# A change to a kernel

A Trainium2 kernel in raw Bass. Each change is traced through the code before it is run; then its result is given, and at the end why.

## The inputs

From the reference program:

~~~python
D_MODEL = 1024
BATCH = 1
SEQ = 512
DEPTH = 2
P_DIM = 256
D_FF = 2816
ML_HEADS = 4
ML_QK_DIM = 64
ML_V_DIM = 128
ML_CHUNK = 64
SW_Q_HEADS = 8
SW_KV_HEADS = 2
SW_HEAD_DIM = 64
WINDOW = 128
REL_BUCKETS = 32
REL_MAX_DIST = 128
EPS = 1e-6
ML_QK_W = ML_HEADS * ML_QK_DIM
ML_V_W = ML_HEADS * ML_V_DIM
SW_Q_W = SW_Q_HEADS * SW_HEAD_DIM
SW_KV_W = SW_KV_HEADS * SW_HEAD_DIM
SPLITS = (ML_QK_W, ML_QK_W, ML_V_W, ML_V_W, ML_HEADS, ML_HEADS, SW_Q_W, SW_KV_W, SW_KV_W, D_MODEL, D_MODEL)
D_IN = 2 * ML_QK_W + 2 * ML_V_W + 2 * ML_HEADS + SW_Q_W + 2 * SW_KV_W + 2 * D_MODEL
CHUNK = 128
D_MIX = D_MODEL
GMLP_HEADS = 4
GMLP_HEAD_DIM = 64
GMLP_W = GMLP_HEADS * GMLP_HEAD_DIM
SSD_HEADS = 6
SSD_HEAD_DIM = 64
SSD_W = SSD_HEADS * SSD_HEAD_DIM
SSD_GROUPS = 2
SSD_STATE = 64
SSD_CONV = 4
SSD_XBC = SSD_W + 2 * SSD_GROUPS * SSD_STATE
MLA_HEADS = 6
MLA_NOPE = 64
MLA_ROPE = 32
MLA_V = 64
MLA_W = MLA_HEADS * MLA_V
MLA_Q_RANK = 384
MLA_KV_RANK = 256
ROPE_BASE = 10000.0
def setup_inputs(seed=0):
    out = dict(first_inputs(seed))
    for name, value in second_inputs(seed + 1).items():
        if name != "x":
            out[name + "_2"] = value
    return out
def setup_inputs(seed=0):
    import zlib
    import numpy as np
    out = dict(_drawn_inputs(seed))
    spreads = {}
    factors = {'b_igate': 64.0,
     'q_norm': 6.9,
     'k_norm': 5.016,
     'sinks': 8.0,
     'ple_norm': 3.348,
     'norm_mix_g_2': 3.145,
     'gmlp_v_norm_g_2': 8.0,
     'gmlp_b_s_2': 8.0,
     'ssd_conv_b_2': 3.773,
     'ssd_norm_g_2': 18.49,
     'mla_q_norm_g_2': 8.0,
     'mla_kv_norm_g_2': 8.0,
     'norm_mlp_g_2': 2.956,
     'final_norm_g_2': 7.833,
     'ssd_d_2': 8.0}
    for name, (base, spread) in spreads.items():
        noise = np.random.default_rng([zlib.crc32(name.encode()), seed]).standard_normal(out[name].shape)
        drawn = base * np.exp(spread * noise) if base else spread * noise
        out[name] = __import__('jax').numpy.asarray(drawn.astype(out[name].dtype))
    for name, factor in factors.items():
        out[name] = (out[name] * factor).astype(out[name].dtype)
    return out
~~~

## The kernel

This version passes the check below. Parts that the changes do not touch are left out, as marked.

~~~python
from contextlib import ExitStack
import concourse.bass as bass
from concourse import mybir
F32 = mybir.dt.float32
F32R = mybir.dt.float32r
BF16 = mybir.dt.bfloat16
ALU = mybir.AluOpType
ACT = mybir.ActivationFunctionType
AX = mybir.AxisListType
P = 128
S = 512
D = 1024
KT = D // P
NT = S // P
EPS = 1e-6
# ... lines 16 to 30 left out
SSD_H = 6
MLA_H = 6
MLA_D = 96
DT_COL = 1536
CQ_COL = 1542
# ... lines 36 to 46 left out
S2_IN, S2_QB, S2_KVB, S2_OUT, S2_MLP = 0, 18, 21, 24, 32
T2_IN, T2_QB, T2_KVB, T2_OUT, T2_MLP = 0, 18, 24, 31, 39
ORDER2 = [0, 1, 2, 3, 7, 8, 9, 10, 11, 12, 4, 5, 6, 13, 14, 15, 16, 17]
U_DT, U_Z, U_C = 9, 10, 13
R_FFN1, R_MIX, R_FFN2, R_PLE, R_MLOUT, R_QN, R_KN, R1 = 0, 8, 16, 24, 32, 36, 37, 38
Q_MIX, Q_MLP, Q_CQ, Q_CKV, Q_SSD, Q_GV, Q_CB, Q_CW, R2 = 0, 8, 16, 19, 21, 24, 26, 31, 51
C_IDENT, C_ROT, C_DUP0, C_DUP1, C_MQS, C_MSQ, C_TRI, C_BACK = [P * n for n in range(8)]
C_PICK = C_ROT
C_SEL = C_ROT + MLA_D
CONSTS = 8 * P
# ... lines 57 to 67 left out
def at(layer, per_layer, const, i=None, step=0):
    e = const if layer is None else layer * per_layer + const
    return e if i is None else e + i * step
def program(nc, a):
    ctx = ExitStack()
    with ctx:
        cursor = [16512]
        def place(name, shape, dt=F32, offset=None):
            size = 2 if dt == BF16 else 4
            for n in shape[1:]:
                size *= n
            if offset is None:
                offset = cursor[0]
                cursor[0] += (size + 31) // 32 * 32
            return nc.alloc_sbuf_tensor_at(name, shape, dt, offset=offset)
        def sem(name):
            return ctx.enter_context(nc.semaphore(name))
        p2 = place("p2", [P, 2 * R2 + KT])
        small = place("small", [P, 64])
        g_first = small[:, 48:48 + KT]
        d_skip_now = place("d_skip_now", [P, 3])
        dt_now = place("dt_now", [SSD_H, 2])
        b_gate_now = place("b_gate_now", [ML_H, 2])
        pick = place("pick", [P, SSD_H], F32R)
        sinks_now = place("sinks_now", [P, SW_H])
        p1 = place("p1", [P, 2 * R1])
        assert cursor[0] <= 9 * 2048, cursor[0]
        cursor[0] = 9 * 2048
        x_sb = place("x_sb", [P, KT, S])
        xh = place("xh", [P, KT, S], F32R)
        xl = place("xl", [P, KT, S], F32R)
        raw = [place(f"raw{n}", [P, SLAB]) for n in range(RAW_SLOTS)]
        wh = [place(f"wh{n}", [P, SLAB], F32R) for n in range(SPLIT_SLOTS)]
        wl = [place(f"wl{n}", [P, SLAB], F32R) for n in range(SPLIT_SLOTS)]
        tmp_all = place("tmp_all", [P, 4, S])
        tmp = [tmp_all[:, n, :] for n in range(4)]
        p_tok = tmp_all[:, 0:2, :].rearrange("p a (b c) -> p (a b) c", b=2)
        rstd = place("rstd", [P, S])
        rows_hl = place("rows_hl", [P, S], F32R, offset=cursor[0])
        acc = place("acc", [P, S])
        var = place("var", [P, S])
        const = place("const", [P, CONSTS])
        ones = place("ones", [P, P])
        union = cursor[0]
        gate_h = place("gate_h", [P, 2, KT, ML_H], F32R)
        gate_l = place("gate_l", [P, 2, KT, ML_H], F32R)
        gate_raw = place("gate_raw", [P, KT, 8])
        sel4 = place("sel4", [ML_H, P])
        mask16 = place("mask16", [P, 2, P], BF16, offset=union)
        a_col = place("a_col", [P, NT, SSD_H], offset=union + 1024)
        dt_col = place("dt_col", [P, NT, SSD_H], offset=union + 1024 + 96)
        c_col = place("c_col", [P, NT, ML_H])
        assert cursor[0] <= 63 * 2048 and union + 1280 <= cursor[0]
        cursor[0] = 63 * 2048
        bias_at = cursor[0]
        bias = place("bias", [P, SW_H, 2 * P])
        pth = place("pth", [P, 2, S], F32R, offset=bias_at)
        ptl = place("ptl", [P, 2, S], F32R, offset=bias_at + 4096)
        rope = place("rope", [P, S], offset=bias_at)
        region = cursor[0]
        assert region % 2048 == 0
        def at_kb(name, kb, shape, dt=F32):
            return place(name, shape, dt, offset=region + int(kb * 1024))
# ... lines 131 to 139 left out
        toep = place("toep", [P, TOEP], offset=bias_at)
# ... lines 141 to 149 left out
        ml_p = [at_kb(f"ml_p{h}", kb, [P, 1280]) for h, kb in enumerate((58, 63, 68, 8))]
        neg_md = [at_kb(f"neg_md{n}", 76 + 2 * n, [P, S]) for n in range(2)]
        gate = [at_kb(f"gate{n}", kb, [P, S])
                for n, kb in enumerate((80, 82, 84, 86, 44, 46, 48, 42, 58, 60, 62, 64, 66))] + tmp[0:3]
# ... lines 154 to 160 left out
        gate_sg = at_kb("gate_sg", 0, [P, KT, S])
        ple_sb = at_kb("ple_sb", 16, [P, S])
        proj2 = at_kb("proj2", 0, [P, 18, S])
        q96 = [at_kb(f"q96_{h}", kb, [MLA_D, S]) for h, kb in enumerate((72, 74, 4, 6, 8, 10))]
        k96 = at_kb("k96", 12, [MLA_D, MLA_H, S])
        conv = at_kb("conv", 36, [P, 5, S])
        xs_tok = at_kb("xs_tok", 46, [P, NT, 384])
        v_tok = at_kb("v_tok", 81, [P, NT, MLA_H, 65])
        o_tok = at_kb("o_tok", 46, [P, NT, 384])
        cqh = at_kb("cqh", 52, [P, 3, S], F32R)
        cql = at_kb("cql", 58, [P, 3, S], F32R)
        ckh = at_kb("ckh", 64, [P, 2, S], F32R)
        ckl = at_kb("ckl", 68, [P, 2, S], F32R)
        gv_sq = at_kb("gv_sq", 72, [P, 2, S])
        gv_tok = at_kb("gv_tok", 76, [P, NT, 2 * P])
# ... lines 176 to 184 stand in the diff
        swapped = [at_kb(f"swapped{n}", 28 + 2 * n, [P, S]) for n in range(2)]
        prob = at_kb("prob", 60, [P, 4, S])
        prob_t = at_kb("prob_t", 52, [P, 4, S])
        y_sb = [at_kb("y_sb0", 32, [P, 4, S]), at_kb("y_sb1", 76, [P, 4, S])]
        out_tok = at_kb("out_tok", 0, [P, NT, D])
        assert region + 88 * 1024 <= nc.sbuf_usable_end, (region + 88 * 1024, nc.sbuf_usable_end)
        ident = const[:, C_IDENT:C_IDENT + P]
        mask_qs = const[:, C_MQS:C_MQS + P]
        mask_sq = const[:, C_MSQ:C_MSQ + P]
        tri_st = const[:, C_TRI:C_TRI + P]
        bank = [ctx.enter_context(nc.psum_tensor(f"bank{n}", [P, S], F32)) for n in range(4)]
        mb = ctx.enter_context(nc.psum_tensor("mb", [P, 4, S], F32))
        B4, B5, B6, B7 = (mb[:, n, :] for n in range(4))
        scratch = nc.dram_tensor("toeplitz_rows", [SW_H, P, TOEP], F32, kind="Internal").ap()
        names = """split_done slab_used hi_ready tile_ready tile_evacuated setup_first setup_const setup_rows setup_rel
# ... lines 200 to 208 left out
            gm_psum gm_done conv_done conv_silu z_silu xs_turned xs_copied
            dt_pre dt_log dt_rows_done dcol_turned dcol_copied cb_ready cb_copied abc_ready abc_copied sw_ready
            sp_ready y_psum y_done y_squared y_ss y_inv y_rs y_bc y_bc_read y_scaled y_rounded ssd_done
            c_squared c_ss c_inv c_rs c_bc c_scaled c_split rope_landed small_landed acc_made rk_psum rot_done
# ... lines 213 to 219 left out
        def tiles_out(B, L, t, i=None, step=0):
            return at(L, B.tiles, B.base_tile + t + 1 + TILE_BANKS, i, step)
        def tiles_in(B, L, t, i=None, step=0):
# ... lines 223 to 229 left out
        def _(sp):
# ... lines 231 to 236 left out
            def cols(w, L, c0, width, i=None, step=0):
                c = c0 if i is None else i * step + c0
                sl = slice(c0, c0 + width) if i is None else bass.ds(c, width)
                return w[bass.ds(L, 1), :, sl].rearrange("l (k p) c -> p (l k) c", p=P)
            def rows2c(w, L, r0, c0, i=None, step=0):
                sl = slice(r0, r0 + 2 * P) if i is None else bass.ds(i * step + r0, 2 * P)
                return w[bass.ds(L, 1), sl, c0:c0 + S].rearrange("l (k p) c -> p (l k) c", p=P)
            sp.dma_start(ident, a["const_pack"][:, C_IDENT:C_IDENT + P]).then_inc(s.setup_first, 16)
# ... lines 245 to 263 left out
            with sp.Fori(0, 2) as L:
# ... lines 265 to 276 left out
                sp.dma_start(sinks_now[:], a["sinks"][bass.ds(L, 1), :].to_broadcast([P, SW_H])).then_inc(s.small_landed, 16)
# ... lines 278 to 296 left out
            with sp.Fori(0, 2) as L:
# ... lines 298 to 301 left out
                for u, tile in enumerate(ORDER2):
# ... lines 303 to 322 left out
                    else:
                        c0 = tile * P if tile < 12 else CQ_COL + (tile - 13) * P
# ... lines 325 to 363 left out
        def _(gp):
            gp.memset(ones[:], 1.0).then_inc(s.consts_ready, 1)
# ... lines 366 to 373 left out
            gp.tensor_copy(rel_wide[:], rel[:, :, None].to_broadcast([33, SW_H, TOEP_REP])).then_inc(s.consts_ready, 1)
# ... lines 375 to 384 left out
        def _(pe):
# ... lines 386 to 397 left out
            def unit(B, L, n, t, rh, rl, i=None, step=0, tstep=None, wait_k=None, width=P, kts=KT, c0=0, pitch=P,
# ... lines 399 to 420 left out
            def sum_squares(B, L, k):
                pe.wait_ge(s.ss_ready, half_no(B, L, k, 1))
                pe.matmul(B4, ones[:], acc[:], start=True, stop=True).then_inc(s.ss_psum, 1)
# ... lines 424 to 444 left out
            def picked(h):
                return pick[64:96 + SSD_H, h:h + 1].to_broadcast([32 + SSD_H, P])
# ... lines 447 to 465 left out
            turn(B4[:, 2 * R1 + 2 * R2:2 * R1 + 2 * R2 + KT], rows3[:], KT).then_inc(s.setup_t, 1)
# ... lines 467 to 507 left out
            def mlstm(L):
# ... lines 509 to 535 left out
                def minus_m(pair):
# ... lines 537 to 545 left out
                    else:
                        pe.matmul(B4, sel4[:], var[0:ML_H, :], start=True, stop=True).then_inc(s.bc_ready, 1)
# ... lines 548 to 612 left out
            def swa(L):
# ... lines 614 to 624 left out
                for h in range(ML_H):
                    rows = slice(32 * h, 32 * h + 32)
# ... lines 627 to 714 left out
            def ple(L):
# ... lines 716 to 735 left out
                for half in range(2):
                    for u in range(4):
# ... lines 738 to 748 left out
                        elif u == 3:
# ... lines 750 to 761 left out
            def more_in2(L, u):
                unit(Block2, L, S2_IN + u, T2_IN + u, xh, xl)
            def query_unit(L, h):
                unit(Block2, L, S2_QB + h // 2, T2_QB + h, cqh, cql, kts=3, c0=(h % 2) * P, pitch=2 * P,
                     new=h % 2 == 0)
            def gmlp(L):
                for u in range(4, 6):
                    more_in2(L, u)
                pe.wait_ge(s.gv_squared, at(L, 1, 1))
                pe.wait_ge(s.inv_var, norm_no(Block2, L, 0))
                for k in range(2):
                    last = pe.matmul(B4, ones[:], gv_sq[:, k, :], start=k == 0, stop=k == 1)
# ... lines 774 to 778 left out
                for u in range(6, 8):
                    more_in2(L, u)
                pe.wait_ge(s.gv_normed, at(L, 1, 1))
                for t in range(NT):
                    for k in range(2):
                        o = (t % 2) * 2 * P + k * P
                        last = turn(mb[:, 1 + t // 2, o:o + P], proj2[:, 2 + k, t * P:(t + 1) * P])
                last.then_inc(s.gv_turned, 1)
                for u in range(8, 10):
                    more_in2(L, u)
# ... lines 789 to 791 left out
                for k in range(2):
                    pe.matmul(mb[:, k, :], const[0:2, C_BACK:C_BACK + P], bs_now[:, k, None, :].to_broadcast([2, NT, P]),
# ... lines 794 to 798 left out
                            last = pe.matmul(out, gv_tok[:, c, h * 64:h * 64 + 64], ws_t[:, h, :], start=False,
                                             stop=c == NT - 1)
                last.then_inc(s.gm_psum, 1)
            def ssd(L):
                more_in2(L, U_Z)
                pe.wait_ge(s.conv_silu, at(L, 1, 1))
                pe.wait_ge(s.gm_done, at(L, 1, 1))
                for t in range(NT):
                    for k in range(3):
                        last = turn(mb[:, t, k * P:(k + 1) * P], conv[:, k, t * P:(t + 1) * P])
                last.then_inc(s.xs_turned, 1)
                more_in2(L, U_Z + 1)
                pe.wait_ge(s.dt_rows_done, at(L, 1, 1))
                pe.wait_ge(s.xs_copied, at(L, 1, 1))
                for t in range(NT):
# ... lines 814 to 874 stand in the diff
                for h in range(4, MLA_H):
                    query_unit(L, h)
                pe.wait_ge(s.y_squared, at(L, 1, 1))
                for half, k in ((0, 0), (64, 2)):
                    out = B7[half:half + 64, :]
                    pe.matmul(out, ones[:, 0:64], y_sq[:, k, :], start=True, stop=False)
                    last = pe.matmul(out, ones[half:half + 64, 0:64], y_sq[half:half + 64, 1, :], start=False, stop=True)
                last.then_inc(s.y_ss, 1)
                for i in range(3):
                    unit(B, L, S2_KVB, T2_KVB + i, ckh, ckl, kts=2, c0=i * P, pitch=3 * P, new=i == 0)
                pe.wait_ge(s.c_scaled, at(L, 1, 1))
                pe.wait_ge(s.acc_made, at(L, 1, 1))
                for t in range(NT):
                    last = pe.matmul(B4[:, t:t + 1], tmp[2][64:65, t * P:(t + 1) * P], ones[64:65, 0:1], start=True, stop=True)
                last.then_inc(s.rk_psum, 1)
                def values(part):
# ... lines 891 to 893 left out
                    for t in range(NT):
# ... lines 895 to 897 left out
                        for k in range(2):
                            c, tok = k * 192, slice(t * P, (t + 1) * P)
# ... lines 900 to 951 left out
                for g in range(2):
                    last = pe.matmul(mb[:, 2 + g, :], const[:, C_IDENT + 64 * g:C_IDENT + 64 * g + 1].to_broadcast([P, P]),
                                     tmp[0][:], start=True, stop=True)
# ... lines 955 to 1026 left out
            pe.wait_ge(s.tile_evacuated, tiles_out(Block2, 1, T2_MLP + 2 * (HALF2 + 8) - 1))
# ... lines 1028 to 1039 left out
        def _(act):
            def round_hi(B, L, n, i=None, step=0):
# ... lines 1042 to 1050 left out
                act.activation(wh[n % SPLIT_SLOTS][:], raw[n % RAW_SLOTS][:], ACT.Copy).then_inc(s.hi_ready, 1)
            def ahead(B, L, n, count, i=None, step=0):
                for k in range(count):
                    if n + k + AHEAD < B.slabs:
                        round_hi(B, L, n + k + AHEAD, i, step)
# ... lines 1056 to 1070 left out
            def ffn(L, k, n, t, silu0):
                norm(Block1, L, k, n)
                def pair(f, i=None):
                    act.wait_ge(s.tile_evacuated, tiles_out(Block1, L, t + 2 * f, i, 4))
                    act.activation(tmp[f % 2][:], tmp[f % 2][:], ACT.Silu).then_inc(s.silu_done, 1)
# ... lines 1076 to 1089 left out
            def mlstm(L):
# ... lines 1091 to 1101 left out
                act.activation(var[0:ML_H, :], ml_rows[7][:], ACT.Exp, scale=-1.0).then_inc(s.emt_done, 1)
# ... lines 1103 to 1118 left out
                for pair in range(2):
# ... lines 1120 to 1123 left out
                    for h in range(2 * pair, 2 * pair + 2):
                        act.wait_ge(s.head_done, at(L, ML_H, h + 1))
                        act.activation(tmp[h][:], mb[:, 2 + h % 2, :], ACT.Square).then_inc(s.num_sq, 1)
# ... lines 1127 to 1129 left out
                act.activation(acc[:], B5, ACT.Abs).then_inc(s.abs_done, 1)
                ahead(Block1, L, S_GATE + 5, 1)
            def swa(L):
# ... lines 1133 to 1139 left out
                act.activation(tmp[3][0:32, :], tmp[3][0:32, :], ACT.Sqrt).then_inc(s.qk_rs, 1)
                act.wait_ge(s.ml_bc_read, at(L, ML_H, ML_H))
                act.activation(hah[:], num_sb[:], ACT.Copy).then_inc(s.ha_rounded, 1)
                gates(L, 0)
                for b in range(8):
# ... lines 1145 to 1150 left out
                    act.activation(small[:, 16:20], small[:, 8:12], ACT.Exp).then_inc(s.ex_ready, 1)
# ... lines 1152 to 1166 left out
            def ple(L):
                after, La = (Block1, 1) if L == 0 else (Block2, 0)
                square_half(Block1, L, 3, 1)
                ahead(Block1, L, S_PLE, 1)
                act.wait_ge(s.tile_evacuated, tiles_out(Block1, L, T_FFN2 + 51))
                act.wait_ge(s.tile_ready, tiles_in(Block1, L, T_PLE))
                act.activation(ple_sb[:], bank[T_PLE % TILE_BANKS][:], ACT.Copy).then_inc(s.tile_evacuated, 1)
                ahead(Block1, L, S_PLE + 1, 1)
                act.wait_ge(s.inv_var, norm_no(Block1, L, 3))
                act.activation(rstd[:], var[:], ACT.Sqrt).then_inc(s.rstd_ready, 1)
                for j in range(KT):
                    if j < 3:
                        ahead(Block1, L, S_PLE + 2 + j, 1)
                    elif 4 <= j < 4 + AHEAD:
# ... lines 1181 to 1183 left out
                    if j == 3:
                        ahead(Block1, L, S_PLE + 5, 1)
                        square_half(Block1, L, Block1.norms, 0)
                        ahead(Block1, L, S_PLE + 6, 1)
# ... lines 1188 to 1207 left out
            act.dma_start(const[:, P:CONSTS], a["const_pack"][:, P:CONSTS]).then_inc(s.setup_const, 16)
            act.dma_start(sel4[:], a["sel4"]).then_inc(s.setup_const, 16)
            def copy_x(j):
                act.activation(x_sb[:, j, :], x_banks[j], ACT.Copy).then_inc(s.setup_copied, 1)
            x_banks = [b[:] for b in bank] + [B4, B5, B6, B7]
# ... lines 1213 to 1225 left out
            act.dma_start(scratch.rearrange("h (r e) c -> (h r) e c", e=SW_H), toep[:, None, :].to_broadcast([P, SW_H, TOEP]))\
               .then_inc(s.toep_out, 16)
            for L in range(2):
                ffn(L, 0, S_FFN1, T_FFN1, 0)
                norm(Block1, L, 1, S_IN)
                ahead(Block1, L, S_IN + 4, 8)
# ... lines 1232 to 1236 left out
            def gmlp(L):
                for u in range(4):
                    act.wait_ge(s.tile_evacuated, tiles_out(Block2, L, T2_IN + u))
                    act.activation(proj2[:, u, :], proj2[:, u, :], ACT.Gelu_apprx_tanh)
# ... lines 1241 to 1243 left out
                act.activation(gv_sq[:], proj2[:, 2:4, :], ACT.Square).then_inc(s.gv_squared, 1)
                ahead(Block2, L, S2_IN + 4, 2)
                act.wait_ge(s.gv_inv, at(L, 1, 1))
                act.activation(tmp[1][:], tmp[0][:], ACT.Sqrt).then_inc(s.gv_rs, 1)
                ahead(Block2, L, S2_IN + 6, 4)
            def ssd(L):
                act.wait_ge(s.conv_done, at(L, 1, 1))
                act.activation(conv[:], conv[:], ACT.Silu).then_inc(s.conv_silu, 1)
                ahead(Block2, L, S2_IN + U_Z, 1)
                act.wait_ge(s.dt_pre, at(L, 1, 1))
                act.activation(tmp[3][0:SSD_H, :], tmp[2][0:SSD_H, :], ACT.Abs)
                act.drain()
                act.activation(tmp[1][0:SSD_H, :], tmp[3][0:SSD_H, :], ACT.Exp, scale=-1.0)
                act.activation(small[0:SSD_H, 1:2], dt_now[:, 1:2], ACT.Exp)
                act.drain()
                act.activation(tmp[3][0:SSD_H, :], tmp[1][0:SSD_H, :], ACT.Ln, bias=1.0).then_inc(s.dt_log, 1)
                ahead(Block2, L, S2_IN + U_Z + 1, 1)
                def weights(h):
                    act.wait_ge(s.abc_copied, at(L, SSD_H, h + 1))
                    for j in range(NT):
# ... lines 1264 to 1279 stand in the diff
                    if h == 3:
                        act.wait_ge(s.tile_evacuated, tiles_out(Block2, L, T2_IN + U_C + 4))
                        act.activation(c_sq[:], proj2[:, 13:18, :], ACT.Square).then_inc(s.c_squared, 1)
                    ahead(Block2, L, S2_IN + U_C + 1 + h, 1)
                    if h == 4:
                        act.wait_ge(s.c_inv, at(L, 1, 1))
                        act.activation(tmp[2][:], tmp[2][:], ACT.Sqrt).then_inc(s.c_rs, 1)
                act.wait_ge(s.c_bc, at(L, 1, 1))
                act.activation(var[:], B5, ACT.Copy).then_inc(s.c_scaled, 1)
            def mla(L):
                act.wait_ge(s.y_done, at(L, 3, 3))
                act.activation(y_sq[:], conv[:, 0:3, :], ACT.Square).then_inc(s.y_squared, 1)
                ahead(Block2, L, S2_QB + 2, 1)
                act.wait_ge(s.rot_done, at(L, 2, 1))
                act.activation(k96[64:MLA_D, :, :], k_rot[64:MLA_D, None, :].to_broadcast([32, MLA_H, S]), ACT.Copy)\
                   .then_inc(s.key_rows, 1)
                act.wait_ge(s.y_inv, at(L, 1, 1))
                act.activation(tmp[0][:], tmp[0][:], ACT.Sqrt).then_inc(s.y_rs, 1)
                act.wait_ge(s.rk_psum, at(L, 1, 1))
                act.activation(small[:, 56:56 + NT], B4[:, 0:NT], ACT.Copy)
                act.activation(v_tok[:, :, :, 64], ones[:, 0:NT * MLA_H].rearrange("p (t h) -> p t h", t=NT), ACT.Copy)
                act.drain()
                for t in range(NT):
                    n = T2_KVB + 3 + t
                    act.wait_ge(s.tile_ready, tiles_in(Block2, L, n))
                    act.activation(v_tok[:, t, :, 0:64],
                                   bank[(Block2.base_tile + n) % TILE_BANKS][:, 0:6 * 64].rearrange("p (h c) -> p h c", h=MLA_H),
                                   ACT.Copy, scale=small[:, 56 + t:57 + t]).then_inc(s.tile_evacuated, 1)
                def copied(c):
                    n = c % NT
                    act.wait_ge(s.at_ready, at(L, 24, c + 1))
                    act.activation(prob_t[:, c % 4, 0:(n + 1) * P], mb[:, c % 2, 0:(n + 1) * P], ACT.Copy)\
                       .then_inc(s.at_copied, 1)
                for c in range(NT * MLA_H):
# ... lines 1314 to 1318 left out
                    act.activation(prob[:, c % 4, 0:w], bank[c % TILE_BANKS][:, 0:w], ACT.Exp,
# ... lines 1320 to 1322 left out
                    if c == 10:
                        act.wait_ge(s.y_scaled, at(L, 1, 1))
                        act.activation(xh[:, 2:5, :], tmp_all[:, 1:4, :], ACT.Copy).then_inc(s.y_rounded, 1)
                    if c in (4, 8, 12):
                        ahead(Block2, L, S2_KVB + c // 4 - 1, 1)
                copied(NT * MLA_H - 1)
            for L in range(2):
                B = Block2
# ... lines 1331 to 1333 left out
                norm(B, L, 0, S2_IN)
# ... lines 1335 to 1337 left out
                ahead(B, L, S2_OUT, 5)
                square_half(B, L, 1, 0)
                ahead(B, L, S2_OUT + 5, 3)
                norm(B, L, 1, S2_MLP)
                with act.Fori(1, 2 * FT2 // 4 - 2) as i:
                    ahead(B, L, S2_MLP, 4, i, 4)
                ahead(B, L, B2_SLABS - 8, 2)
                square_half(B, L, B.norms, 0)
                ahead(B, L, B2_SLABS - 6, 6)
            last_gain = lambda j: p2[:, 2 * R2 + j:2 * R2 + j + 1]
            for j in range(4):
                act.activation(y_sb[0][:, j, :], x_sb[:, j, :], ACT.Copy, scale=last_gain(j)).then_inc(s.fin_y, 1)
            act.wait_ge(s.ss_ready, half_no(Last, None, 0, 0))
            for j in range(4, KT):
                act.wait_ge(s.tile_evacuated, tiles_out(Block2, 1, T2_MLP + 2 * (HALF2 + 8) - KT + j))
                act.activation(tmp[j - 4][:], x_sb[:, j, :], ACT.Square).then_inc(s.fin_squared, 1)
                act.activation(y_sb[1][:, j - 4, :], x_sb[:, j, :], ACT.Copy, scale=last_gain(j)).then_inc(s.fin_y, 1)
# ... lines 1355 to 1357 left out
            for t in range(NT):
                act.wait_ge(s.fin_turned, NT + t + 1)
                act.activation(out_tok[:, t, S:2 * S], bank[t][:], ACT.Copy, scale=small[:, 4 + t:5 + t]).then_inc(s.fin_scaled, 1)
        @block.vector
        def _(dve):
# ... lines 1363 to 1366 left out
            def invert(out, sums, scale):
                dve.tensor_scalar(out, sums, scale, EPS, ALU.mult, ALU.add)
                dve.drain()
                return dve.reciprocal(out, out)
            def read_tile(B, L, t, out, scale, i=None, step=0, rows=(0, P), inc=1):
# ... lines 1372 to 1401 left out
            def norm(B, L, k, g):
# ... lines 1403 to 1411 left out
                invert(var[:], B4, 1.0 / D).then_inc(s.inv_var, 1)
# ... lines 1413 to 1415 left out
            def add_x(B, L, t, j, scale=1.0, inc=1):
                dve.wait_ge(s.tile_ready, tiles_in(B, L, t))
                dve.scalar_tensor_tensor(out=x_sb[:, j, :], in0=bank[(B.base_tile + t) % TILE_BANKS][:], scalar=scale,
                                         in1=x_sb[:, j, :], op0=ALU.mult, op1=ALU.add).then_inc(s.tile_evacuated, inc)
# ... lines 1420 to 1428 left out
            dve.tensor_copy(toep[:], B5[:, 0:TOEP]).then_inc(s.toep_row, 1)
# ... lines 1430 to 1456 left out
            def mlstm(L):
# ... lines 1458 to 1467 left out
                dve.tensor_scalar(fp[:], fp[:], b_gate_now[:, 1:2], None, ALU.add).then_inc(s.gate_pre, 1)
# ... lines 1469 to 1485 left out
                dve.tensor_tensor(mt[:], mm[:], fc[:], ALU.add).then_inc(s.ml_rows_done, 1)
# ... lines 1487 to 1491 left out
                dve.tensor_copy(c_col[:].rearrange("p t h -> p (t h)"), B5[:, 0:NT * ML_H]).then_inc(s.c_copied, 1)
                more_in(L, 15)
                def minus_m(h):
                    dve.wait_ge(s.bc_ready, at(L, ML_H + 1, h + 1))
                    row = mb[:, h % 2, :].rearrange("p (t q) -> p t q", t=NT)
                    dve.tensor_tensor(neg_md[h % 2][:].rearrange("p (t q) -> p t q", t=NT), row,
                                      mask_sq[:, None, :].to_broadcast([P, NT, P]), ALU.add).then_inc(s.bc_copied, 1)
                def weighted(pair, j):
                    o, w = ML_OFF[j], S - j * P
                    for side in range(2):
                        h = 2 * pair + side
                        dve.wait_ge(s.sc_ready, at(L, 16, 8 * pair + 2 * (3 if j == 2 else j) + side + 1))
# ... lines 1504 to 1548 left out
            def swa(L):
# ... lines 1550 to 1554 left out
                dve.reciprocal(tmp[3][0:32, :], tmp[3][0:32, :]).then_inc(s.qk_inv, 1)
# ... lines 1556 to 1593 left out
                for b in range(8):
# ... lines 1595 to 1607 left out
                    if b == 0:
                        dve.wait_ge(s.v_turned, at(L, 5, 5))
                        dve.tensor_copy(sv_tok[:].rearrange("p t c -> p (t c)"), B6).then_inc(s.v_copied, 1)
# ... lines 1611 to 1680 left out
            def more_in2(L, u):
                tile = ORDER2[u]
                scaled_tile(Block2, L, 0, T2_IN + u, proj2[:, tile, :])
            def convolve(L, k):
                w = lambda tap: p2[:, L * R2 + Q_CW + 5 * tap + k:L * R2 + Q_CW + 5 * tap + k + 1]
                dve.drain()
                part = B7 if k else B6
                dve.tensor_scalar(part, proj2[:, 7 + k, :], w(3), p2[:, L * R2 + Q_CB + k:L * R2 + Q_CB + k + 1], ALU.mult,
                                  ALU.add)
                for tap in range(3):
                    lag = 3 - tap
                    dve.drain()
                    if tap == 0:
                        dve.tensor_copy(conv[:, k, 0:1], part[:, 0:1])
                    out = part if tap < 2 else conv[:, k, :]
                    last = dve.scalar_tensor_tensor(out=out[:, lag:S], in0=proj2[:, 7 + k, 0:S - lag], scalar=w(tap),
                                                    in1=part[:, lag:S], op0=ALU.mult, op1=ALU.add)
                return last
            def gmlp(L):
                for u in range(5):
                    more_in2(L, u)
                convolve(L, 0)
                more_in2(L, 5)
                dve.wait_ge(s.gv_ss, at(L, 1, 1))
                invert(tmp[0][:], B4, 1.0 / (2 * P)).then_inc(s.gv_inv, 1)
                dve.wait_ge(s.ws_turned, at(L, 1, 1))
                dve.tensor_tensor(ws_t[:], B7.rearrange("p (h t) -> p h t", h=4),
                                  tri_st[:, None, :].to_broadcast([P, 4, P]), ALU.mult).then_inc(s.ws_copied, 1)
                more_in2(L, 6)
                dve.wait_ge(s.gv_rs, at(L, 1, 1))
                for k in range(2):
                    last = dve.scalar_tensor_tensor(out=proj2[:, 2 + k, :], in0=proj2[:, 2 + k, :],
                                                    scalar=p2[:, L * R2 + Q_GV + k:L * R2 + Q_GV + k + 1], in1=tmp[1][:], op0=ALU.mult,
# ... lines 1714 to 1716 left out
                more_in2(L, 7)
# ... lines 1718 to 1723 left out
                more_in2(L, 8)
                convolve(L, 4).then_inc(s.conv_done, 1)
                more_in2(L, U_DT)
                dve.drain()
                dve.wait_ge(s.small_landed, at(L, 5 * 16, 2 * 3 * 16 + 5 * 16))
                dve.tensor_scalar(tmp[2][0:SSD_H, :], proj2[0:SSD_H, 12, :], dt_now[:, 0:1], None, ALU.add)\
                   .then_inc(s.dt_pre, 1)
                dve.wait_ge(s.gm_psum, at(L, 1, 1))
                for k in range(2):
                    last = dve.tensor_tensor(proj2[:, k, :], mb[:, k, :], proj2[:, k, :], ALU.mult)
                last.then_inc(s.gm_done, 1)
            def query_scale(L):
                dve.wait_ge(s.rope_landed, 16)
                dve.wait_ge(s.c_bc, at(L, 1, 1))
                dve.scalar_tensor_tensor(out=acc[:], in0=B4, scalar=-MLA_SCALE, in1=rope[:], op0=ALU.mult, op1=ALU.mult)\
                   .then_inc(s.acc_made, 1)
                dve.drain()
            def query(L, h):
                rows, again = slice(64, MLA_D), slice(MLA_D, P)
                t, other = T2_QB + h, swapped[h % 2]
                src = bank[(Block2.base_tile + t) % TILE_BANKS]
                dve.wait_ge(s.tile_ready, tiles_in(Block2, L, t))
                dve.tensor_tensor(other[rows, :], src[again, :], acc[again, :], ALU.mult)
                dve.tensor_tensor(q96[h][:], src[0:MLA_D, :], acc[0:MLA_D, :], ALU.mult).then_inc(s.tile_evacuated, 1)
                dve.drain()
                dve.tensor_tensor(q96[h][rows, :], q96[h][rows, :], other[rows, :], ALU.add)
            def ssd(L):
# ... lines 1751 to 1754 left out
                pre, e1 = tmp[2][0:SSD_H, :], tmp[3][0:SSD_H, :]
                dve.memset(rows_hl[64:P, :].bitcast(F32), 0.0)
                more_in2(L, U_Z)
                dve.wait_ge(s.xs_turned, at(L, 1, 1))
                for t in range(NT):
                    last = dve.tensor_copy(xs_tok[:, t, :], mb[:, t, 0:384])
                last.then_inc(s.xs_copied, 1)
                dve.wait_ge(s.dt_log, at(L, 1, 1))
                dve.scalar_tensor_tensor(out=var[0:SSD_H, :], in0=pre, scalar=0.0, in1=e1, op0=ALU.max, op1=ALU.add)
                dve.tensor_scalar(small[0:SSD_H, 2:3], small[0:SSD_H, 1:2], -1.0, None, ALU.mult)
                dve.drain()
                dve.tensor_scalar(tmp[0][0:SSD_H, :], var[0:SSD_H, :], small[0:SSD_H, 2:3], None, ALU.mult)
                dve.drain()
                dve.tensor_tensor_scan(acc[0:SSD_H, :], ones[0:SSD_H, 0:1].to_broadcast([SSD_H, S]), tmp[0][0:SSD_H, :], 0.0,
                                       ALU.mult, ALU.add).then_inc(s.dt_rows_done, 1)
                dve.drain()
                split_rows(acc[0:SSD_H, :], SSD_H, 1.0)
                more_in2(L, U_Z + 1)
                dve.wait_ge(s.dcol_turned, at(L, 1, 1))
# ... lines 1774 to 1788 stand in the diff
                    hi, lo = (cqh[:, k, :], cql[:, k, :]) if k < 3 else (ckh[:, k - 3, :], ckl[:, k - 3, :])
                    g = p2[:, L * R2 + Q_CQ + k:L * R2 + Q_CQ + k + 1]
                    dve.drain()
                    dve.tensor_scalar(hi, proj2[:, 13 + k, :], g, None, ALU.mult)
                    dve.drain()
                    return dve.scalar_tensor_tensor(out=lo, in0=proj2[:, 13 + k, :], scalar=g, in1=hi.bitcast(F32),
# ... lines 1795 to 1838 stand in the diff
                for h in range(2, 4):
                    query(L, h)
                dve.tensor_tensor(k_rot[rows, :], proj2[rows, 12, :], rope[rows, :], ALU.mult)
                dve.drain()
                dve.tensor_tensor(swapped[0][rows, :], proj2[again, 12, :], rope[again, :], ALU.mult)
                dve.drain()
                dve.tensor_tensor(k_rot[rows, :], k_rot[rows, :], swapped[0][rows, :], ALU.add).then_inc(s.rot_done, 1)
                dve.drain()
                for h in range(4, MLA_H):
                    query(L, h)
                dve.wait_ge(s.c_scaled, at(L, 1, 1))
                for i in range(3):
                    t = T2_KVB + i
                    src = bank[(B.base_tile + t) % TILE_BANKS]
                    dve.wait_ge(s.tile_ready, tiles_in(B, L, t))
# ... lines 1854 to 1858 left out
                dve.tensor_scalar(tmp[0][:], B7, 1.0 / 192, EPS, ALU.mult, ALU.add)
                dve.drain()
                dve.reciprocal(tmp[0][:], tmp[0][:]).then_inc(s.y_inv, 1)
# ... lines 1862 to 1866 left out
                def scan_scaled():
                    dve.wait_ge(s.y_bc, at(L, 1, 1))
                    for k, scale in ((0, B6), (2, B7), (1, tmp[0][:])):
                        last = dve.scalar_tensor_tensor(out=tmp[1 + k][:], in0=conv[:, k, :], in1=scale, op0=ALU.mult,
# ... lines 1871 to 1878 left out
                def head_scaled(h):
# ... lines 1880 to 1884 left out
                    dve.tensor_tensor(o_tok[:, :, h * 64:h * 64 + 64], head[:, :, 0:64],
                                      share[:, :, None].to_broadcast([P, NT, 64]), ALU.mult).then_inc(s.ao_scaled, 1)
# ... lines 1887 to 1892 left out
                for c in range(blocks):
# ... lines 1894 to 1899 left out
                    if c in (8, 16):
                        k = c // 8 - 1
                        split(xh[:, k, :], xl[:, k, :], proj2[:, k, :]).then_inc(s.ssd_done, 1)
# ... lines 1903 to 1908 left out
            for L in range(2):
                B = Block2
# ... lines 1911 to 1922 left out
                for half in range(2):
                    t0 = T2_MLP + half * (HALF2 + 8)
                    with dve.Fori(0, HALF2 // 4) as i:
                        for f in range(4):
                            ta, tb = tmp[f % 2], tmp[2 + f % 2]
# ... lines 1928 to 1956 left out
ML_OFF = [0, 512, 896, 1152]
# ... lines 1958 to 1964 left out
    for half in range(2):
# ... lines 1966 to 2007 left out
~~~

## The check

Each version is built for the chip and then run in the instruction-level simulator with its race detector on. The run must end, and the outputs must be finite and agree with the reference within bounds. A version can fail by a data race, a semaphore race, a deadlock, NaN or inf, wrong values, a read of memory that it has not written, or a refusal by the build. The simulator fills memory that was never written with NaN and refuses most reads of bytes that still belong to an earlier tile. The race detector takes semaphore waits and drains, with what follows from them, as order. Queue order serves between TensorE's matmuls and transposes, except in the row-tile case below; on another engine it does not order a compute instruction's write after an earlier compute instruction's read, whatever the distance. It also counts as data races, when nothing orders them, two engines on one PSUM bank and 32-partition quadrant, reads included; two matmuls from different row tiles of one tiling mode into one bank and quadrant; and two Pool instructions in which different Q7 cores both read or both write the same 16 partitions, the cores being counted from each operand's start partition. A wait on an engine's compute instruction covers its earlier compute instructions. Most reads of SBUF or PSUM bytes last written under another tensor's name are refused, padding included.

## Change 1, to the kernel above

~~~diff
--- before.py
+++ after.py
@@ -176,9 +176,11 @@
         ws_t = at_kb("ws_t", 80, [P, 4, P])
         ws_raw = at_kb("ws_raw", 82, [P, 4, P])
         bs_now = at_kb("bs_now", 84, [2, 2, P])
-        cb = at_kb("cb", 72, [P, 1280])
+        cb_g0 = at_kb("cb0", 72, [P, 1280])
+        cb_g1 = [at_kb(f"cb1_{j}", kb, [P, S - j * P]) for j, kb in enumerate((4, 6, 87, 7.5))]
+        cb = [[cb_g0[:, ML_OFF[j]:ML_OFF[j] + S - j * P] for j in range(NT)], [c[:] for c in cb_g1]]
         sd_w = at_kb("sd_w", 77, [P, 1280])
-        sd_p = at_kb("sd_p", 82, [P, 1280])
+        sd_p = [at_kb("sd_p0", 82, [P, 1280]), place("sd_p1", [P, 1280], offset=bias_at + 2048)]
         y_sq = at_kb("y_sq", 77, [P, 3, S])
         c_sq = at_kb("c_sq", 14, [P, 5, S])
         k_rot = at_kb("k_rot", 26, [P, S])
@@ -814,61 +816,62 @@
                     turn(B5[:, t * SSD_H:(t + 1) * SSD_H], acc[0:SSD_H, t * P:(t + 1) * P], SSD_H)
                     last = turn(B5[:, 64 + t * SSD_H:64 + (t + 1) * SSD_H], var[0:SSD_H, t * P:(t + 1) * P], SSD_H)
                 last.then_inc(s.dcol_turned, 1)
-                def products(g):
-                    for j in range(NT):
-                        c = 4 * g + j
-                        if c >= 2:
-                            pe.wait_ge(s.cb_copied, at(L, 8, c - 1))
-                        elif c == 0:
-                            pe.wait_ge(s.dcol_copied, at(L, 1, 1))
-                        if c == 5:
-                            pe.wait_ge(s.y_done, at(L, 3, 1))
-                        pe.matmul(mb[:, 1 + j % 2, 0:S - j * P], conv[64 * g:64 * g + 64, 3, j * P:(j + 1) * P],
+                def products(j):
+                    if j in (1, 2):
+                        pe.wait_ge(s.cb_copied, at(L, 8, 2 * j))
+                    c0 = 2 * P if j == 3 else 0
+                    for g in range(2):
+                        pe.matmul(mb[:, 2 + g, c0:c0 + S - j * P], conv[64 * g:64 * g + 64, 3, j * P:(j + 1) * P],
                                   conv[64 * g:64 * g + 64, 4, j * P:S], start=True, stop=True).then_inc(s.cb_ready, 1)
                 def decays(h):
-                    if h:
-                        pe.wait_ge(s.abc_copied, at(L, SSD_H, h))
-                    pe.matmul(B4, picked(h), rows_hl[64:96 + SSD_H, :], start=True, stop=True).then_inc(s.abc_ready, 1)
+                    if h == 1:
+                        pe.wait_ge(s.dcol_copied, at(L, 1, 1))
+                    elif h:
+                        pe.wait_ge(s.sw_ready, at(L, 24, 4 * (h - 2) + 4))
+                    pe.matmul(mb[:, h % 2, :], picked(h), rows_hl[64:96 + SSD_H, :], start=True, stop=True)\
+                      .then_inc(s.abc_ready, 1)
+                products(0)
                 pe.wait_ge(s.rows_split, at(L, 1, 3))
                 decays(0)
                 more_in2(L, U_Z + 2)
+                decays(1)
+                products(1)
                 more_in2(L, U_C)
-                for h in range(SSD_H):
-                    tile, half = h // 2, 64 * (h % 2)
-                    if h % 3 == 0:
-                        products(h // 3)
-                    if h < SSD_H - 1:
-                        decays(h + 1)
-                    if h < 4:
-                        more_in2(L, U_C + 1 + h)
+                products(2)
+                products(3)
+                for i in range(3):
+                    if i < 2:
+                        more_in2(L, U_C + 1 + 2 * i)
+                        decays(2 * i + 2)
+                        decays(2 * i + 3)
+                        more_in2(L, U_C + 2 + 2 * i)
                     else:
-                        if h == 4:
-                            pe.wait_ge(s.c_squared, at(L, 1, 1))
-                            pe.wait_ge(s.cb_copied, at(L, 8, 8))
-                            for k in range(3):
-                                pe.matmul(B5[0:64, :], ones[:, 0:64], c_sq[:, k, :], start=k == 0, stop=k == 2)
-                            for k in range(2):
-                                last = pe.matmul(B5[64:P, :], ones[:, 0:64], c_sq[:, 3 + k, :], start=k == 0, stop=k == 1)
-                            last.then_inc(s.c_ss, 1)
-                            pe.wait_ge(s.c_split, at(L, 1, 1))
-                        query_unit(L, 2 * (h - 4))
-                        if h == SSD_H - 1:
-                            pe.wait_ge(s.c_rs, at(L, 1, 1))
-                            pe.wait_ge(s.abc_copied, at(L, SSD_H, SSD_H))
-                            for g in range(2):
-                                last = pe.matmul(mb[:, g, :],
-                                                 const[:, C_IDENT + 64 * g:C_IDENT + 64 * g + 1].to_broadcast([P, P]),
-                                                 tmp[2][:], start=True, stop=True)
-                            last.then_inc(s.c_bc, 1)
-                        query_unit(L, 2 * (h - 4) + 1)
-                    out = mb[half:half + 64, 2 + tile % 2, :]
+                        pe.wait_ge(s.c_squared, at(L, 1, 1))
+                        pe.wait_ge(s.y_done, at(L, 3, 1))
+                        for k in range(3):
+                            pe.matmul(B6[0:64, :], ones[:, 0:64], c_sq[:, k, :], start=k == 0, stop=k == 2)
+                        for k in range(2):
+                            last = pe.matmul(B6[64:P, :], ones[:, 0:64], c_sq[:, 3 + k, :], start=k == 0, stop=k == 1)
+                        last.then_inc(s.c_ss, 1)
+                        pe.wait_ge(s.c_split, at(L, 1, 1))
+                        for h in range(4):
+                            query_unit(L, h)
+                        pe.wait_ge(s.c_rs, at(L, 1, 1))
+                        pe.wait_ge(s.sw_ready, at(L, 24, 24))
+                        for g in range(2):
+                            rows = slice(64 * g, 64 * g + 64)
+                            last = pe.matmul(mb[:, g, :],
+                                             const[rows, C_IDENT + 64 * g:C_IDENT + 64 * g + 1].to_broadcast([64, P]),
+                                             tmp[2][rows, :], start=True, stop=True)
+                        last.then_inc(s.c_bc, 1)
+                    pe.wait_ge(s.sp_ready, at(L, 24, 8 * i + 8))
                     for j in range(NT):
-                        pe.wait_ge(s.sp_ready, at(L, 24, 4 * h + j + 1))
-                        if j == 0 and h == 4:
-                            pe.wait_ge(s.y_done, at(L, 3, 1))
                         o = ML_OFF[j]
-                        last = pe.matmul(out[:, j * P:S], xs_tok[:, j, h * 64:h * 64 + 64], sd_p[:, o:o + S - j * P],
-                                         start=j == 0, stop=j == 3)
+                        for side in range(2):
+                            h = 2 * i + side
+                            last = pe.matmul(mb[64 * side:64 * side + 64, 2 + i % 2, j * P:S],
+                                             xs_tok[:, j, h * 64:h * 64 + 64], sd_p[side][:, o:o + S - j * P],
+                                             start=j == 0, stop=j == 3)
                     last.then_inc(s.y_psum, 1)
             def mla(L):
                 B = Block2
@@ -1264,16 +1267,26 @@
                         if h:
                             act.wait_ge(s.sp_ready, at(L, 24, 4 * h - 3 + j))
                         o = ML_OFF[j]
-                        last = act.activation(sd_w[:, o:o + P], tmp[1][:, j * P:(j + 1) * P], ACT.Exp,
+                        last = act.activation(sd_w[:, o:o + P], tmp[h % 2][:, j * P:(j + 1) * P], ACT.Exp,
                                               bias=a_col[:, j, h:h + 1])
                         if j < NT - 1:
-                            last = act.activation(sd_w[:, o + P:o + S - j * P], tmp[0][:, (j + 1) * P:S], ACT.Exp,
+                            last = act.activation(sd_w[:, o + P:o + S - j * P], mb[:, h % 2, (j + 1) * P:S], ACT.Exp,
                                                   bias=a_col[:, j, h:h + 1])
                         last.then_inc(s.sw_ready, 1)
+                def products(j):
+                    c0 = 2 * P if j == 3 else 0
+                    for g in range(2):
+                        act.wait_ge(s.cb_ready, at(L, 8, 2 * j + g + 1))
+                        act.activation(cb[g][j], mb[:, 2 + g, c0:c0 + S - j * P], ACT.Copy).then_inc(s.cb_copied, 1)
+                products(0)
                 weights(0)
-                ahead(Block2, L, S2_IN + U_Z + 2, 2)
+                ahead(Block2, L, S2_IN + U_Z + 2, 1)
+                products(1)
+                ahead(Block2, L, S2_IN + U_Z + 3, 1)
                 act.wait_ge(s.tile_evacuated, tiles_out(Block2, L, T2_IN + U_Z + 2))
                 act.activation(proj2[:, 4:7, :], proj2[:, 4:7, :], ACT.Silu).then_inc(s.z_silu, 1)
+                products(2)
+                products(3)
                 for h in range(SSD_H):
                     if h < SSD_H - 1:
                         weights(h + 1)
@@ -1774,15 +1787,10 @@
                 dve.tensor_scalar(a_col[:].rearrange("p t h -> p (t h)"), B5[:, 0:NT * SSD_H], -1.0, None, ALU.mult)
                 dve.tensor_copy(dt_col[:].rearrange("p t h -> p (t h)"), B5[:, 64:64 + NT * SSD_H]).then_inc(s.dcol_copied, 1)
                 dve.drain()
-                def products(g):
-                    for j in range(NT):
-                        o, w = ML_OFF[j], S - j * P
-                        dve.wait_ge(s.cb_ready, at(L, 8, 4 * g + j + 1))
-                        dve.tensor_copy(cb[:, o:o + w], mb[:, 1 + j % 2, 0:w]).then_inc(s.cb_copied, 1)
                 def decays(h):
                     dve.wait_ge(s.abc_ready, at(L, SSD_H, h + 1))
-                    dve.tensor_copy(tmp[0][:], B4)
-                    dve.tensor_tensor(tmp[1][:].rearrange("p (t q) -> p t q", t=NT), B4.rearrange("p (t q) -> p t q", t=NT),
+                    dve.tensor_tensor(tmp[h % 2][:].rearrange("p (t q) -> p t q", t=NT),
+                                      mb[:, h % 2, :].rearrange("p (t q) -> p t q", t=NT),
                                       mask_sq[:, None, :].to_broadcast([P, NT, P]), ALU.add).then_inc(s.abc_copied, 1)
                 def latent(k):
                     more_in2(L, U_C + k)
@@ -1795,44 +1803,42 @@
                                                     op0=ALU.mult, op1=ALU.subtract)
                 decays(0)
                 more_in2(L, U_Z + 2)
+                decays(1)
                 latent(0)
-                for h in range(SSD_H):
-                    tile = h // 2
-                    if h % 3 == 0:
-                        products(h // 3)
-                        dve.drain()
-                    for j in range(NT):
-                        o, w = ML_OFF[j], S - j * P
-                        dve.wait_ge(s.sw_ready, at(L, 24, 4 * h + j + 1))
-                        if h and j == 0:
-                            dve.wait_ge(s.y_psum, at(L, SSD_H, h))
-                        dve.scalar_tensor_tensor(out=sd_p[:, o:o + w], in0=cb[:, o:o + w], scalar=dt_col[:, j, h:h + 1],
-                                                 in1=sd_w[:, o:o + w], op0=ALU.mult, op1=ALU.mult).then_inc(s.sp_ready, 1)
-                    if h < SSD_H - 1:
-                        decays(h + 1)
-                    if h < 3:
-                        latent(1 + h)
-                    elif h == 3:
-                        latent(4).then_inc(s.c_split, 1)
-                    elif h == 4:
+                for i in range(3):
+                    if i == 2:
                         dve.wait_ge(s.c_ss, at(L, 1, 1))
-                        dve.tensor_scalar(tmp[2][0:64, :], B5[0:64, :], 1.0 / 384, EPS, ALU.mult, ALU.add)
-                        dve.tensor_scalar(tmp[2][64:P, :], B5[64:P, :], 1.0 / 256, EPS, ALU.mult, ALU.add)
+                        dve.tensor_scalar(tmp[2][0:64, :], B6[0:64, :], 1.0 / 384, EPS, ALU.mult, ALU.add)
+                        dve.tensor_scalar(tmp[2][64:P, :], B6[64:P, :], 1.0 / 256, EPS, ALU.mult, ALU.add)
                         dve.drain()
                         dve.reciprocal(tmp[2][:], tmp[2][:]).then_inc(s.c_inv, 1)
+                    for side in range(2):
+                        h = 2 * i + side
+                        for j in range(NT):
+                            o, w = ML_OFF[j], S - j * P
+                            if h == 0:
+                                dve.wait_ge(s.cb_copied, at(L, 8, 2 * j + 2))
+                            dve.wait_ge(s.sw_ready, at(L, 24, 4 * h + j + 1))
+                            dve.scalar_tensor_tensor(out=sd_p[side][:, o:o + w], in0=cb[h // 3][j], scalar=dt_col[:, j, h:h + 1],
+                                                     in1=sd_w[:, o:o + w], op0=ALU.mult, op1=ALU.mult).then_inc(s.sp_ready, 1)
+                    if i < 2:
+                        decays(2 * i + 2)
+                        decays(2 * i + 3)
+                        latent(2 * i + 1)
+                        last = latent(2 * i + 2)
+                        if i:
+                            last.then_inc(s.c_split, 1)
                     else:
                         query_scale(L)
-                        for q in range(2):
-                            query(L, q)
-                    if h % 2:
-                        dve.wait_ge(s.y_psum, at(L, SSD_H, h + 1))
-                        if h == 1:
-                            dve.wait_ge(s.z_silu, at(L, 1, 1))
-                        dve.scalar_tensor_tensor(out=conv[:, tile, :], in0=conv[:, tile, :], scalar=d_skip_now[:, tile:tile + 1],
-                                                 in1=mb[:, 2 + tile % 2, :], op0=ALU.mult, op1=ALU.add)
-                        dve.drain()
-                        dve.tensor_tensor(conv[:, tile, :], proj2[:, 4 + tile, :], conv[:, tile, :], ALU.mult)\
-                           .then_inc(s.y_done, 1)
+                        query(L, 0)
+                    dve.wait_ge(s.y_psum, at(L, 3, i + 1))
+                    if i == 0:
+                        dve.wait_ge(s.z_silu, at(L, 1, 1))
+                    dve.scalar_tensor_tensor(out=conv[:, i, :], in0=conv[:, i, :], scalar=d_skip_now[:, i:i + 1],
+                                             in1=mb[:, 2 + i % 2, :], op0=ALU.mult, op1=ALU.add)
+                    dve.drain()
+                    dve.tensor_tensor(conv[:, i, :], proj2[:, 4 + i, :], conv[:, i, :], ALU.mult).then_inc(s.y_done, 1)
+                query(L, 1)
             def mla(L):
                 B = Block2
                 rows, again = slice(64, MLA_D), slice(MLA_D, P)
~~~

### Trace

1. Hunks in order.
 - Placement: `cb` becomes `cb_g0` (72–77 KB) and four `cb_g1` tiles at 4, 6, 87 and 7.5 KB. `sd_p` becomes two buffers, at 82–87 KB and at `bias_at + 2048`.
 - PE `ssd`: `products(j)` writes both groups into `mb[:, 2]` and `mb[:, 3]`. `decays(h)` goes to `mb[:, h % 2]`. `c_ss` moves to B6, `c_bc` uses K=64 rows, and two heads per trip accumulate into `mb[:, 2 + i % 2]`.
 - ACT: `weights` reads `tmp[h % 2]` and PSUM. New `products(j)` copies to `cb[g][j]` and counts `cb_copied`.
 - DVE: `products` is gone and `decays` makes one masked sum. The loop runs over `i` and `side`, and `y_psum` is awaited at 1, 2, 3.

2. Sizes. `cb_g1` is 2048 B at 4 KB, 1536 B at 6 KB, 1024 B at 87 KB and 512 B at 7.5 KB, so it covers 4–8 KB and 87–88 KB. The assert allows 88 KB. `proj2` tile n lies at 2n KB, so 4–8 KB is tiles 2 and 3, the normed gate values. PE's last printed reads of them are the `turn` calls for `gv_turned`, issued before `cb_ready`, and ACT waits on `cb_ready` before writing. The z tiles 4:7 begin at 8 KB and are untouched. `cb_g0` reaches 77 KB over `gv_tok` (76–80 KB), whose PE readers precede `gm_psum`, also before `cb_ready`.

3. `sd_p[1]` takes bytes 2048 to 7168 of the bias area. `rope` takes bytes 0 to 2048 there, so it survives. `pth`, `ptl` and `bias` overlap it; their uses are mostly left out. Every read of `sd_p1` follows a write of the same `ML_OFF[j]` range under that name.

4. Can `decays` overwrite a bank that is still being read? h=0 writes B4 after `xs_copied`. h=1 writes B5 after `dcol_copied`, which covers DVE's reads of the transposed columns. h=2 waits `sw_ready` 4, the end of ACT's reads of B4 in `weights(0)`; ACT had itself waited `abc_copied` 1, so DVE's read is covered too. h=5 waits `sw_ready` 16. `tmp[h % 2]` is rewritten only after `abc_ready`, which carries the same order.

5. Now the product banks, in PE order.
 - `products(0)`: g=0 writes B6 columns 0–511 and `cb_ready` becomes 1; g=1 writes B7 and it becomes 2. `xs_copied` was awaited earlier.
 - `products(1)`: waits `cb_copied` 2, then writes 384 columns of each, counts 3 and 4.
 - `products(2)`: waits `cb_copied` 4, then writes 256 columns from 0, counts 5 and 6.
 - `products(3)`: `if j in (1, 2)` is false, so there is no wait. `c0 = 2 * P`, so it writes columns 256–383 of B6 (count 7) and of B7 (count 8).

6. ACT's side: `act.wait_ge(s.cb_ready, at(L, 8, 2 * j + g + 1))`. For j=2, g=0 the value is 5 (L=0), then it reads `mb[:, 2, 0:256]`, which is B6. Is PE's write to B6 for j=3 ordered with that read? The write is issued two matmuls after count 5 with nothing between that waits on ACT. `cb_copied` 4, the last ACT progress PE demanded, comes before the read. ACT does not wait for count 7 before reading.

7. Could another ACT wait close it? Between `products(1)` and `products(2)` ACT runs `ahead`, waits `tile_evacuated` for `U_Z + 2`, and does the Silu with `z_silu`. On PE `more_in2(L, U_Z + 2)` is issued before `products(1)`, so that wait says nothing about `products(3)`. The Silu may delay ACT past PE in practice, but that is timing and not order.

8. Do disjoint columns help? The Trainium skill's PSUM page makes a collision a matter of bank × quadrant, whatever the columns; both accesses cover all 128 partitions. The same holds for g=1: ACT waits 6 and reads B7 0–255, while PE's count-8 write goes to B7. The mLSTM code packs similarly and awaits `2 * (3 if j == 2 else j) + side + 1`, meaning that its j=2 consumer waits for the j=3 product. Here that form is absent.

9. Row tiles: B6 receives only rows 0–63 products and B7 only rows 64–127. The later `out` matmuls have K=128. `c_bc` writes B4 from rows 0–63 after `decays(4)` used rows from 64, but `sw_ready` 24 stands between them. The column `C_IDENT + 64g` has its one at partition 64g, inside the slice, so the value is right.

10. Outputs: i=0 writes B6 after `sp_ready` 8. Those DVE instructions followed `cb_copied` 8, so ACT's product reads are over. `c_ss` in B6 waits `y_done` 1. i=2 rewrites B6 after `sp_ready` 24, and DVE's reads of the sums precede those instructions. `sd_p` reuse: `decays(2)` does not cover it, but DVE waited `y_psum` 1 at the end of i=0, before h=2 writes, and PE's increment covers both sides.

11. Deadlock walk: ACT's `weights(1)` needs `sp_ready` 1 to 4, from h=0. `weights(2)` needs `abc_copied` 3, made after h=1; PE's `decays(2)` needs `sw_ready` 4 and `decays(3)` needs 8. At i=2 DVE waits `c_ss`, PE waits `c_squared`, and ACT gives it at h=3 after `weights(4)`, whose `sp_ready` 16 is from i=1. No cycle appears; AHEAD is not printed.

12. Weighing: placement, counts and values hold where visible. The one finding is ACT's j=2 read of B6 and B7 against PE's j=3 write in the same bank and quadrants, with no semaphore path either way. It is met in the first Block2 layer. The forecast is a data race reported as a PSUM bank conflict.

Verdict before the run: it fails with a data race (chance of passing: 8 in 100).

### Result

The version failed with a data race.

~~~text
PsumBankConflict: PSUM bank conflict (core 0): Activation READ(mb) and the earlier PE WRITE(mb) both use PSUM bank 6, partitions 0-31, and nothing orders them: the earlier instruction is PE instruction #10147 and engine Activation is only synchronized with PE instructions through #10145.
Prior Instruction I-9193 :  PE Matmult out=[dt.float32@mb_set+1280:[[2048, 128], [1, 128]]] in=[dt.float32@conv_151_set+2432:[[2560, 64], [1, 128]], dt.float32@conv_151_set+1920:[[2560, 64], [1, 128]]] start_tensor_calc=True stop_tensor_calc=True tile_size=(64, 128) tile_position=(0, 0)  update:S[cb_ready]++1
Current Instruction I-15100 : ACT Activation wait:S[cb_ready]>=5 out=[dt.float32@cb0_164_set+896:[[1280, 128], [1, 256]]] in=[dt.float32@mb_set+1024:[[2048, 128], [1, 256]], 0, 1, 0] func=ActivationFunctionType.Copy  update:S[cb_copied]++1
~~~

## Trying a fix

Step 6 found it, with steps 7 and 8: the Activation read waits `cb_ready` 5, while PE #10147, count 7, writes bank 6; #10145 is the count-5 write. The j=2 copies must wait for 7 and 8; the packed columns then stay, with no extra PE stall.

~~~diff
--- before.py
+++ after.py
@@ -1277,5 +1277,5 @@
                     c0 = 2 * P if j == 3 else 0
                     for g in range(2):
-                        act.wait_ge(s.cb_ready, at(L, 8, 2 * j + g + 1))
+                        act.wait_ge(s.cb_ready, at(L, 8, 2 * (3 if j == 2 else j) + g + 1))
                         act.activation(cb[g][j], mb[:, 2 + g, c0:c0 + S - j * P], ACT.Copy).then_inc(s.cb_copied, 1)
                 products(0)
~~~

The j=2 copy of B6 now follows count 7 and that of B7 follows count 8, and PE next writes these banks after `sp_ready` 8 and 16. Counts and columns stay. PE reaches `products(3)` needing only `cb_copied` 4, so the longer wait closes no cycle. A first fault may have hidden another in the left-out users of the bias area, of 87 KB, or in the slab lookahead; the printed orders hold, so passing is likely. Chance of passing: 82 in 100.

The patched version passed the check.

The pass confirms that the race on both product banks is gone. The patch cures it: the j=2 copies now follow the last product write to their bank, and the packed columns stay. It gives up only overlap: each j=2 copy now starts after the j=3 product in its own bank, and so the B6 copy also starts after the j=2 product in B7. The pass also covers the bias area, the bytes at 87 KB and the slab lookahead, which the forecast named as left-out risks, in the simulator; it was not run on a chip.

## Why change 1 failed

The deciding rule is bank × quadrant, not columns; the check above and the Trainium skill's PSUM page both state it. The removed code alternated `mb[:, 1 + j % 2, ...]`, and from c=2 waited `cb_copied` c − 1 before refilling a bank.

By that page overlapping accesses on a chip raise `PSUM_COLLISION` and can return wrong read data, so harm is real if they coincide (not run).

The trace in hindsight. The forecast of a data race was right, by the cause the message reports. Steps 5, 6 and 8 decided it and hold: the missing guard, the low wait count, and disjoint columns as no defence. Recounted in fp32 elements, offset 1024 is the start of `mb[:, 2]`, which is B6, and 1280 is its column 256. The B7 pair of step 8 is the second place, and the patched version's wait for 8 at j=2, g=1 closes it as well. The pass also settles in the simulator the visible placements and the deadlock walk of step 11, where AHEAD was not printed, and the bias-area uses of step 3.

To carry over. When a change puts an access into other columns of a PSUM bank and 32-partition quadrant that another engine also reads or writes, check that one of the two accesses waits for the other. Here either the read of the earlier product waits for the later write too, or the writer waits for that read.
